# A change to a kernel

A Trainium2 kernel in raw Bass. Each change is traced through the code before it is run; then its result is given, and at the end why.

## The inputs

From the reference program:

~~~python
D_MODEL = 1024
BATCH = 1
SEQ = 256
DEPTH = 2
N_HEADS_MLA = 8
MLA_QK_NOPE = 64
MLA_QK_ROPE = 32
MLA_V = 64
MLA_Q_RANK = 768
MLA_KV_RANK = 256
MLA_QK = MLA_QK_NOPE + MLA_QK_ROPE
N_HEADS_SB = 8
SB_HEAD = 64
N_HEADS_MOBA = 8
MOBA_HEAD = 64
MOBA_BLOCK = 256
MOBA_TOPK = 3
MOBA_Q_CHUNK = 32
Q_BLOCK = 128
ROPE_THETA = 500000.0
PARTIAL_ROPE_DIM = MOBA_HEAD // 4
D_FF = 4 * D_MODEL
N_BRANCH = 3
EPS = 1e-6
NEG_INF = -1e30
W_MLA = N_HEADS_MLA * MLA_V
W_SB = N_HEADS_SB * SB_HEAD
W_MOBA = N_HEADS_MOBA * MOBA_HEAD
IN_SPLITS = (MLA_Q_RANK, MLA_KV_RANK, MLA_QK_ROPE, 3 * W_SB, 3 * W_MOBA, N_BRANCH * D_MODEL)
D_IN = sum(IN_SPLITS)
SPLIT_POINTS = [int(v) for v in np.cumsum(IN_SPLITS)[:-1]]
HEAD_DIM = 64
FOX_HEADS = 4
NSA_HEADS = 8
NSA_KV_GROUPS = 2
DIL_HEADS = 4
MIX_WIDTH = (FOX_HEADS + NSA_HEADS + DIL_HEADS) * HEAD_DIM
DIL_PATTERNS = ((128, 1), (512, 4), (2048, 16))
ROPE_DIM = HEAD_DIM // 4
CMP_BLOCK = 32
CMP_STRIDE = 16
CMP_HIDDEN = 4 * HEAD_DIM
def setup_inputs(seed=0):
    out = dict(first_inputs(seed))
    for name, value in second_inputs(seed + 1).items():
        if name != "x":
            out[name + "_2"] = value
    return out
def setup_inputs(seed=0):
    import zlib
    import numpy as np
    out = dict(_drawn_inputs(seed))
    spreads = {}
    factors = {'norm1_g': 4.941,
     'norm2_g': 2.817,
     'q_norm_g': 8.0,
     'kv_norm_g': 8.0,
     'b_nsa_gate_2': 22.605,
     'cmp_pos_k_2': 8.0,
     'conv_b_2': 5.143}
    for name, (base, spread) in spreads.items():
        noise = np.random.default_rng([zlib.crc32(name.encode()), seed]).standard_normal(out[name].shape)
        drawn = base * np.exp(spread * noise) if base else spread * noise
        out[name] = __import__('jax').numpy.asarray(drawn.astype(out[name].dtype))
    for name, factor in factors.items():
        out[name] = (out[name] * factor).astype(out[name].dtype)
    return out
~~~

## The kernel

This version passes the check below. Parts that the changes do not touch are left out, as marked.

~~~python
import contextlib
import itertools
import math
import numpy as np
import concourse.bass as bass
from concourse import mybir
F32 = mybir.dt.float32
F32R = mybir.dt.float32r
I32 = mybir.dt.int32
ACT = mybir.ActivationFunctionType
ALU = mybir.AluOpType
AX = mybir.AxisListType
P = 128
S, D, DEPTH = 256, 1024, 2
T = S // P
KD = D // P
# ... lines 17 to 20 left out
HD = 64
# ... lines 22 to 25 left out
ATT = QR + KVR + ROPE + 6 * NH * HD
# ... lines 27 to 29 left out
FF1 = 4 * D
ATT_W = 464
UQ_W = NH * QK // 2
FOX, NSA, GRP, DIL = 4, 8, 2, 4
# ... lines 34 to 40 left out
N_IN = DV + DIL * HD
IN2_W = N_IN // 6
assert KS <= 4 * IN2_W and NQ <= 2 * IN2_W and NQ + NSA * HD <= 3 * IN2_W and DQ <= 5 * IN2_W
CMP_L, CMP_ST, CMP_H = 32, 16, 256
NCMP = (S - CMP_L) // CMP_ST + 1
FF2 = 2816
CH = FF2 // P
PIECE = 1024
RAW, HIGH = 10, 4
QUARTERS = 4
# ... lines 51 to 83 left out
    after = np.where(i[None, :] > i[:, None], 0.0, NEG)
# ... lines 85 to 88 left out
        seen = ends[None, :] <= t * P + i[:, None]
        c[:, C_CMASK + t * NCMP:C_CMASK + (t + 1) * NCMP] = seen
        c[:, C_CADD + t * NCMP:C_CADD + (t + 1) * NCMP] = np.where(seen, 0.0, NEG)
    for at, rot in ((0, ROPE), (16, HD // 4), (24, HD // 4)):
# ... lines 93 to 95 left out
def two_blocks(nc, x_in, c_in, positions, w_ada, b_ada, norm1_g, norm2_g, w_in, q_norm_g, w_uq,
# ... lines 97 to 99 left out
               table, out, LAYERS1=DEPTH, LAYERS2=DEPTH):
    ctx = contextlib.ExitStack()
    with ctx:
        def sb(name, shape, dt=F32):
            return ctx.enter_context(nc.sbuf_tensor(name, shape, dt))
        def sem(name):
            return ctx.enter_context(nc.semaphore(name))
        shared = (
            ("featT", [P, KD, S]),
            ("oT", [P, 12, S]),
            ("kvm", [P, T, NH * (QK + HD)]),
# ... lines 111 to 125 stand in the diff
        pcol = sb("pcol", [P, 6, P])
        mod = sb("mod", [P, 32])
# ... lines 128 to 136 left out
        mx = sb("mx", [P, NSM, T])
        rs = sb("rs", [P, NSM, T])
# ... lines 139 to 144 stand in the diff
        qmla = proj[:, :, 0:QR]
        k_mla = kvm[:, :, 0:NH * QK].rearrange("p t (h e) -> p t h e", e=QK)
# ... lines 147 to 155 left out
        hid_parts = gates_r[:, :, :].rearrange("p t n -> p (t n)")[:, 2048:6144].rearrange("p (a b c s) -> p a b c s", a=2, b=2, c=4)
        def slots(of, *at):
# ... lines 158 to 163 stand in the diff
        c_tmp = tiny[:, 8:16]
        rope_t = sm[:, :, :].rearrange("p b n -> p (b n)")[:, 0:4 * 256].rearrange("p (a n) -> p a n", a=4)
# ... lines 166 to 189 left out
        banks = [ctx.enter_context(nc.psum_tensor(f"bank{n}", [P, 512], F32)) for n in range(8)]
# ... lines 191 to 195 left out
        for_act = Tiles("for_act", banks[0:2])
        for_dve = Tiles("for_dve", banks[2:6])
        outputs = Tiles("outputs", banks[6:8])
        piece_used = sem("piece_used")
# ... lines 200 to 207 left out
        bc_loaded = sem("bc_loaded")
        out_stored = sem("out_stored")
        act_chain, dve_chain, pool_chain = sem("act_chain"), sem("dve_chain"), sem("pool_chain")
# ... lines 211 to 220 left out
        scaled = sem("scaled")
# ... lines 222 to 234 left out
        conv_done = sem("conv_done")
        attention_out, gates_tile0 = [], []
        hid_split = sem("hid_split")
        in_2_tile0 = []
        deep_tile0 = []
        hid_tile0 = []
# ... lines 241 to 266 left out
        def put(it, spare=None, later=False):
# ... lines 268 to 295 left out
        def split(w, *cols, rows=(0, KD), per=2, beside=0, spare=None, later=False):
            pieces = [cols_piece(w, k0, k0 + per, *cols, split=True) for k0 in range(rows[0], rows[1], per)]
            split_units.append(pieces)
            for j, it in enumerate(pieces):
                put(it, spare[j] if spare else None, later)
                if beside == 4 or beside == 2 and j % 2:
                    ada_piece()
            return pieces
        def ada_order(l, first, last):
# ... lines 305 to 312 stand in the diff
        for l in range(LAYERS1):
            if l == 0:
# ... lines 315 to 321 left out
            for u in range(11):
                c0 = u * ATT_W if u < 9 else ATT + 512 * (u - 9)
                split(w_in[l], (c0, min(c0 + ATT_W, ATT) if u < 9 else c0 + 512), beside=IN_STEPS[u - 1] if u else 0,
                      spare=spare_1 if u == 0 else None)
# ... lines 326 to 343 left out
            more = l + 1 < LAYERS1
            ada_of_layer = ada_order(l + 1, 0, 4) if more else None
# ... lines 346 to 352 stand in the diff
                split(w_in_2[l], (IN2_W * u, IN2_W * u + IN2_W), spare=spare_2 if u == 0 else None)
            plain(*[cols_piece(w[l], k0, k0 + 4, (0, CMP_H)) for k0 in range(0, 16, 4) for w in (cw1_k, cw1_v)])
            for u in range(2):
                cols = slice(512 * u, 512 * u + 512)
# ... lines 357 to 361 left out
                plain(cols_piece(w, 0, 2, (cols.start, cols.stop)),
                      *[piece(2, 512, [(slice(0, HD), all_k, all_n, lower[:, j:j + 2, :]),
                                       (slice(HD, P), all_k, all_n, upper[:, j:j + 2, :])]) for j in (0, 2)],
                      cols_piece(w, 6, 8, (cols.start, cols.stop)))
# ... lines 366 to 373 stand in the diff
        def turn(src, rows, *dst, scale=1.0):
            return dict(src=src, rows=rows, dst=dst, scale=scale)
# ... lines 376 to 381 left out
        def whole(n, rows=P):
# ... lines 383 to 426 left out
            def more(self, s, k=1):
                key = s.name
                self.n[key] = self.n.get(key, 0) + k
                self.eng.wait_ge(s, self.n[key])
        @block.sync
        def _(sp):
            def row_load(tile, r0, vec, told):
                sp.dma_start(prow[r0:r0 + vec.shape[0] // P, tile, :], vec.rearrange("(r p) -> r p", p=P)).then_inc(told, 16)
# ... lines 435 to 440 left out
            def load(u):
                it = stream[u]
                if u >= RAW:
                    last = stream[u - RAW]
                    sp.wait_ge(used_by[last["reader"]], last["turn"])
                for ps, ks, ns, src in it["parts"]:
                    sp.dma_start(it["raw"][ps, ks, ns], src).then_inc(w_loaded[it["slot"]], 16)
            def broadcast_rows(*rows):
                for a, row in enumerate(rows):
                    sp.dma_start(rowbc[:, a, :], row.partition_broadcast(P)).then_inc(bc_loaded, 16)
# ... lines 451 to 454 left out
            for u in range(len(stream)):
# ... lines 456 to 465 left out
                if u - behind in ff1_at[-1:]:
                    sp.wait_ge(part_ready, PARTS1 * (LAYERS1 - 1) + 4)
# ... lines 468 to 473 left out
            for n in range(2 * T):
                t, cols = n // 2, slice(n % 2 * 512, n % 2 * 512 + 512)
                sp.wait_ge(part_ready, LAST_PART - (2 * T - 1 - n))
                sp.dma_start(out[0][t * P:(t + 1) * P, cols], x[:, t, cols]).then_inc(out_stored, 16)
# ... lines 478 to 482 left out
        def _(pool):
# ... lines 484 to 494 left out
            def rstd_parts(order):
                told = [0, 0]
                for t, hf in order:
                    seen.more(squares)
                    if hf == 0:
                        chain[0] += 1
                        told[t] = chain[0]
                        pool.tensor_scalar(stat[:, 4 + t:5 + t], stat[:, 2 * t:2 * t + 1], EPS, None, ALU.add).then_inc(pool_chain, 1)
                    else:
                        pool.wait_ge(pool_chain, told[t])
                        link(pool.tensor_tensor(stat[:, 6 + t:7 + t], stat[:, 2 * t + 1:2 * t + 2], stat[:, 4 + t:5 + t], ALU.add))
                        pool.tensor_tensor(stat[:, 8 + t:9 + t], stat[:, 6 + t:7 + t], half[:, 0:1], ALU.pow).then_inc(rstd_ready, 1)
# ... lines 507 to 515 left out
                pool.affine_select(out=blocks, in_=blocks, pattern=[[0, 2], [1, P]], compare_op=ALU.is_gt,
                                   fill=0.0, base=0, channel_multiplier=-1).then_inc(told, 1)
# ... lines 518 to 524 stand in the diff
                rstd(16, KVR)
                softmax_heads(mla_jobs)
                for h in range(NH):
                    seen.more(sb_raw)
# ... lines 529 to 542 stand in the diff
            made = {id(for_act): 0, id(for_dve): 0, id(outputs): 0}
            owed = []
            cut = iter(split_units)
            whole_units = iter(plain_units)
            def claim(ring_):
                n = made[id(ring_)]
                made[id(ring_)] = n + 1
                size = len(ring_.banks)
                if n >= size:
                    pe.wait_ge(ring_.read, n - size + 1)
                return ring_.banks[n % size], n + 1
            def mm(o, a, b, start=True, stop=True, full=None):
# ... lines 555 to 557 left out
                elif owed:
                    ins.then_inc(*owed.pop(0))
                return ins
            def flip(o, a, full=None):
# ... lines 562 to 565 left out
                elif owed:
                    ins.then_inc(*owed.pop(0))
# ... lines 568 to 571 left out
            def flip_tile(ready, t):
                seen.more(ready)
                for j, r in enumerate((for_act, for_dve)):
                    b, _n = claim(r)
                    for c in range(4):
                        f = 4 * j + c
                        flip(b[:, c * P:(c + 1) * P], wide[:, t, f * P:(f + 1) * P], r.full if c == 3 else None)
                fresh.update([(t, 0), (t, 4)])
# ... lines 580 to 585 left out
            def features(c, tiles):
                for t in tiles:
                    if (t, c - c % 4) in fresh:
                        fresh.discard((t, c - c % 4))
                        seen.more(feat_last if c >= 4 else feat_first)
            def next_quarters():
                unit = next(cut)
                waited = set()
                def get(j):
                    if j not in waited:
                        waited.add(j)
                        pe.wait_ge(low_ready, unit[j]["q"] + 1)
                    return unit[j]["high"], unit[j]["low"]
                return get, unit[0]["n"]
            def three(o, a, b, start, stop, full=None):
                mm(o, a[0], b[0], start, False)
                mm(o, a[0], b[1], False, False)
                mm(o, a[1], b[0], False, stop, full)
            def feature_parts(c, cols):
                return featT_r[:, c, cols], featL[:, c, cols]
# ... lines 606 to 632 left out
            def tokens_as_ready(second=None):
                get, n = next_quarters()
                for t, r in enumerate((outputs, for_dve)):
                    b, _n = claim(r)
                    for j in range(QUARTERS):
                        w = get(j)
                        for kk in range(2):
                            c = 2 * j + kk
                            features(c, [t])
                            three(b[:, 0:n], feature_parts(c, slice(t * P, t * P + P)), (w[0][:, kk, :], w[1][:, kk, :]),
                                  c == 0, c == KD - 1, r.full if c == KD - 1 else None)
                        if t == 0 and j == 0 and second is not None:
# ... lines 645 to 650 stand in the diff
                    for t in range(T):
                        b, _n = claim(outputs)
# ... lines 653 to 664 left out
            def channels(r, by_quarters):
                get, n = next_quarters()
# ... lines 667 to 702 left out
            def linear_pair(src, ready, flip_after):
                units = [next(whole_units) for _ in range(2)]
                k = sum(it["k"] for it in units[0])
                for t, r in enumerate((for_dve, outputs)):
                    for u, pieces in enumerate(units):
                        b, _n = claim(r)
                        c = 0
                        for i, it in enumerate(pieces):
# ... lines 711 to 713 left out
                            for kk in range(it["k"]):
                                mm(b[:, 0:512], src(c, t), w[:, kk, :], c == 0, c == k - 1,
                                   r.full if c == k - 1 else None)
# ... lines 717 to 742 stand in the diff
                    b, _n = claim(r)
                    for i, it in enumerate(items[j:j + 2]):
# ... lines 745 to 749 left out
                for r in (for_act, for_dve) if wait else ():
                    pe.wait_ge(r.read, made[id(r)])
            def softmax_heads(jobs, beside=None, after_scores=None):
                pt, out_bank = {}, None
                for i in range(len(jobs) + 3):
                    if beside is not None:
                        beside(i)
                    if i < len(jobs):
                        for hd in jobs[i]["heads"]:
                            b, _n = claim(for_dve)
# ... lines 760 to 770 left out
                    if i >= 3:
# ... lines 772 to 778 left out
                        pe.wait_ge(for_act.read, pt[i - 3, 1])
# ... lines 780 to 854 left out
            for l in range(LAYERS1):
                if l == 0:
# ... lines 857 to 859 left out
                    modulation_here(pe_ada[4:8])
# ... lines 861 to 870 stand in the diff
                    else:
# ... lines 872 to 905 left out
                for u in range(8):
# ... lines 907 to 916 stand in the diff
                    b, _n = claim(outputs)
                    for a, c0 in enumerate((KC, VC)):
# ... lines 919 to 925 stand in the diff
                        b, _n = claim(for_dve)
# ... lines 927 to 947 left out
                def compressed(i):
                    if i == 0:
                        pe.wait_ge(for_act.read, at_act[0])
# ... lines 951 to 953 left out
                    elif i == 1:
                        pe.wait_ge(for_act.read, at_act[0])
# ... lines 956 to 964 left out
                    elif i == 2:
                        pe.wait_ge(for_act.read, at_act[0])
# ... lines 967 to 981 left out
                    elif i == 7:
                        pe.wait_ge(for_act.read, at_act[0])
# ... lines 984 to 988 left out
                flip_tile(scaled, 1)
# ... lines 990 to 996 stand in the diff
            chain, got, sums_done = [0], [0], [0]
# ... lines 998 to 1001 left out
            def tile():
                n = got[0]
                got[0] += 1
                act.wait_ge(for_act.full, n + 1)
                return for_act.banks[n % 2]
            def read(ins):
                ins.then_inc(for_act.read, 1)
# ... lines 1009 to 1011 left out
            def highs(n):
                for _ in range(n):
                    it = next(cut)
                    if it["before"]:
                        act.wait_ge(piece_used, it["before"]["turn"])
                    act.wait_ge(w_loaded[it["slot"]], it["loaded"])
                    act.activation(it["high"], it["raw"], ACT.Copy).then_inc(high_ready, 1)
# ... lines 1019 to 1033 left out
            def square_parts(*order, wait=True):
                for t, hf in order:
                    if wait:
                        seen.more(part_ready)
                    square(x[:, t, hf * 512:hf * 512 + 512], t, hf)
            def square_banks(tile0, *order):
                for t, hf in order:
                    r = (for_dve, outputs)[t]
                    n = tile0[t] + hf
                    act.wait_ge(r.full, n + 1)
                    square(r.banks[n % len(r.banks)][:, :], t, hf)
                    bank_squares.append(sums_done[0])
            def high_features(t):
                cols = slice(t * P, (t + 1) * P)
                act.wait_ge(for_act.read, got[0])
                act.activation(featT_r[:, 0:4, cols], featF[:, 0:4, cols], ACT.Copy).then_inc(feat_high, 1)
            def features_out(gain=None, shift=None, parts=False, tiles=range(T)):
                for t in tiles:
                    b = tile()
                    if gain is None:
                        copy_out(featF[:, 0:4, t * P:(t + 1) * P], b[:, :].rearrange("p (c s) -> p c s", c=4))
                        if parts:
                            high_features(t)
                        continue
                    for f in range(4):
                        kw = dict(scale=gain[:, f:f + 1])
                        if shift is not None:
                            kw["bias"] = shift[:, f:f + 1]
                        dst = featF[:, f, :] if parts else lat(f)
                        ins = act.activation(dst[:, t * P:(t + 1) * P], b[:, f * P:(f + 1) * P],
                                             ACT.Identity if shift is not None else ACT.Copy, **kw)
                    read(ins)
                    if parts:
                        high_features(t)
# ... lines 1068 to 1106 left out
            def columns_out(tiles, rows):
# ... lines 1108 to 1111 left out
                act.sem_inc(for_act.read, 1)
# ... lines 1113 to 1119 left out
            def row_load(tile, r0, vec):
                act.dma_start(prow[r0:r0 + vec.shape[0] // P, tile, :], vec.rearrange("(r p) -> r p", p=P)).then_inc(late_loaded, 16)
# ... lines 1122 to 1142 left out
            act.activation(c_tmp, pcol[:, 0, 72:80], ACT.Exp, scale=-1.0).then_inc(c_exp, 1)
            act.wait_ge(x_loaded, 16 * T)
            square_parts(*IN_TURN, wait=False)
            late_loads()
            for l in range(LAYERS1):
                gain, shift = mod[:, 8:16], mod[:, 0:8]
                if l == 0:
                    seen.more(evac_dve)
                    features_out(gain, shift, True)
# ... lines 1152 to 1165 stand in the diff
                    n = min(ATT_W, ATT - c0)
                    copy_out(proj[:, 0, c0:c0 + n], b[:, 0:n])
                    if l == 0 and u == LATE_AT:
                        late_parameters()
                act.wait_ge(for_act.read, got[0])
# ... lines 1171 to 1186 left out
                act.wait_ge(for_act.read, got[0])
# ... lines 1188 to 1210 left out
                for u in range(16):
                    b = tile()
                    dst = hidT[:, 2 * u:2 * u + 2, :].rearrange("p c s -> p (c s)")
                    link(act.activation(dst, b[:, :], ACT.Relu))
                    read(act.activation(dst, dst, ACT.Square))
# ... lines 1216 to 1233 stand in the diff
                    if u == 2:
                        act.preload_act_table_set("natural_log_exp_and_others")
# ... lines 1236 to 1240 left out
                act.wait_ge(for_act.read, got[0])
# ... lines 1242 to 1307 left out
                seen.more(conv_done, 2)
                tile0 = deep_tile0[LAYERS1 + 2 * l + 1]
# ... lines 1310 to 1321 stand in the diff
            seen = Seen(dve)
            chain = [0]
# ... lines 1324 to 1328 left out
            def tile(r):
                n = got.get(id(r), 0)
                got[id(r)] = n + 1
                dve.wait_ge(r.full, n + 1)
                return r.banks[n % len(r.banks)]
            def read(r, ins):
                ins.then_inc(r.read, 1)
            def stored(r):
                dve.wait_ge(r.read, got[id(r)])
            def scale_tokens(tiles=range(T)):
                for t in tiles:
                    seen.more(rstd_ready)
                    dve.tensor_scalar(wide[:, t, :], x[:, t, :], stat[:, 8 + t:9 + t], None, ALU.mult).then_inc(scaled, 1)
# ... lines 1342 to 1345 left out
            def split_unit(between=None):
                for j, it in enumerate(next(cut)):
                    split_quarter(it)
                    if between is not None:
                        between(j)
            begun = []
            def first_quarters(n):
                if n and not begun:
# ... lines 1354 to 1363 stand in the diff
            def split_tokens(t):
                cols = slice(t * P, (t + 1) * P)
# ... lines 1366 to 1371 left out
            def features_out(gain=None, shift=None, parts=False, tiles=range(T)):
                for t in tiles:
                    cols = slice(t * P, (t + 1) * P)
# ... lines 1375 to 1413 left out
            def some_steps(n):
                return lambda j: ada_step() if n == 4 or n == 2 and j % 2 else None
# ... lines 1416 to 1497 left out
            def stick_heads(beside, fill):
                z = {}
                for i in range(NH // 2 + 3):
# ... lines 1501 to 1503 left out
                    if i < NH // 2:
                        for h in (2 * i, 2 * i + 1):
                            z[h] = tile(for_dve)
                            seen.more(sb_log)
                            dve.scalar_tensor_tensor(out=sm[:, h % NSM, :], in0=z[h][:, 0:3 * P], scalar=0.0,
                                                     in1=pT[:, h % NPT, :], op0=ALU.max, op1=ALU.add).then_inc(sb_raw, 1)
# ... lines 1510 to 1550 left out
            def gated(l, g, k, r, t, hf):
                b = tile(r)
                cols = slice(hf * 512, hf * 512 + 512)
                tm = wide[:, 1, 512 * (k % 2):512 * (k % 2) + 512]
                read(r, dve.tensor_tensor(tm, b[:, :], rowbc[:, g, cols], ALU.mult))
                stored(r)
                dve.tensor_tensor(x[:, t, cols], x[:, t, cols], tm, ALU.add).then_inc(part_ready, 1)
            def final_norm(t):
                seen.more(rstd_ready)
                for hf in range(2):
# ... lines 1561 to 1566 stand in the diff
                    for half_ in range(2):
# ... lines 1568 to 1576 left out
                    first_quarters(2)
# ... lines 1578 to 1594 stand in the diff
                    c0 = u * ATT_W
# ... lines 1596 to 1614 left out
                for t in range(T):
                    dve.tensor_scalar(wide[:, t, 0:QR], proj[:, t, 0:QR], stat[:, 14 + t:15 + t], None, ALU.mult)
                    dve.tensor_scalar(wide[:, t, QR:D], proj[:, t, QR:QR + KVR], stat[:, 18 + t:19 + t], None, ALU.mult)\
                       .then_inc(scaled, 1)
# ... lines 1619 to 1696 left out
                first_quarters(1)
# ... lines 1698 to 1704 stand in the diff
                    split_unit(some_steps(FF_STEPS[l][u]))
# ... lines 1706 to 1722 stand in the diff
                r = (for_dve, outputs)[t]
                for hf in range(2):
                    b = tile(r)
                    cols = slice(hf * 512, hf * 512 + 512)
# ... lines 1727 to 1729 left out
            def normed(t):
                seen.more(rstd_ready)
                dve.sem_inc((for_dve, outputs)[t].read, 2)
                for hf in range(2):
                    cols = slice(hf * 512, hf * 512 + 512)
                    dve.scalar_tensor_tensor(out=x[:, t, cols], in0=wide[:, t, cols], scalar=stat[:, 8 + t:9 + t],
                                             in1=x[:, t, cols], op0=ALU.mult, op1=ALU.add).then_inc(part_ready, 1)
            for l in range(LAYERS2):
                fv = lambda a: fox[:, a, :].rearrange("p (t h) -> p t h", t=T)
# ... lines 1739 to 1746 stand in the diff
                        rope(v[:, :, :, 0:8], v[:, :, :, 8:16], 24, 8, (0, T, GRP))
# ... lines 1748 to 1771 left out
                    if u == 5:
                        stored_units(5)
                        for base in (KS, KW):
                            v = proj2[:, :, base:base + GRP * HD].rearrange("p t (h e) -> p t h e", e=HD)
# ... lines 1776 to 1784 stand in the diff
                        b = tile(for_dve)
# ... lines 1786 to 1792 left out
                        for g in range(GRP):
                            rows = slice(HD * g, HD * g + HD)
# ... lines 1795 to 1850 left out
                normed(1)
# ... lines 1852 to 1858 stand in the diff
                        split_unit()
# ... lines 1860 to 1878 left out
                    if j >= 1:
                        m = (j - 1) % 2
# ... lines 1881 to 1902 stand in the diff
         "kv_norm_g", "w_ukv", "w_o_mla", "w_o_sb", "w_o_moba", "w_out", "w_ff1", "w_ff2", "final_norm_g",
# ... lines 1904 to 1906 left out
def kernel(**inputs):
# ... lines 1908 to 1911 left out
    for name in NAMES:
        a = np.ascontiguousarray(inputs[name])
        arrays[f"in_{name}"] = a
        args.append(nc.dram_tensor(f"in_{name}", a.shape, mybir.dt.from_np(a.dtype), kind="ExternalInput").ap())
    table = constants()
    arrays["table"] = table
    args.append(nc.dram_tensor("table", table.shape, F32, kind="ExternalInput").ap())
    args.append(nc.dram_tensor("out_0", (1, S, D), F32, kind="ExternalOutput").ap())
# ... lines 1920 to 1922 left out
~~~

## The check

Each version is built for the chip and then run in the instruction-level simulator with its race detector on. The run must end, and the outputs must be finite and agree with the reference within bounds. A version can fail by a data race, a semaphore race, a deadlock, NaN or inf, wrong values, a read of memory that it has not written, or a refusal by the build. The simulator fills memory that was never written with NaN and refuses most reads of bytes that still belong to an earlier tile.

## Change 1, to the kernel above

~~~diff
--- before.py
+++ after.py
@@ -111,15 +111,15 @@
             ("pT", [P, NPT, 3 * P]),
             ("sm", [P, NSM, 3 * P]),
             ("gates", [P, T, 3 * D]),
+            ("big", [P, 1, 33 * S]),
             ("ring", [P, RAW, PIECE]))
         with contextlib.ExitStack() as first:
-            featT, oT, kvm, pT, sm, gates, ring = [first.enter_context(nc.sbuf_tensor(n, shape, F32)) for n, shape in shared]
-        featT_r, oT_r, kvm_r, pT_r, sm_r, gates_r, ring_r = [sb(n + "_r", shape, F32R) for n, shape in shared]
+            featT, oT, kvm, pT, sm, gates, big, ring = [first.enter_context(nc.sbuf_tensor(n, shape, F32)) for n, shape in shared]
+        featT_r, oT_r, kvm_r, pT_r, sm_r, gates_r, big_r, ring_r = [sb(n + "_r", shape, F32R) for n, shape in shared]
         high = sb("high", [P, HIGH, PIECE], F32R)
         cst = sb("cst", [P, C_N])
         x = sb("x", [P, T, D])
         wide = sb("wide", [P, T, D])
-        big = sb("big", [P, 33 * S])
         qz = sb("qz", [P, 12, S])
         ada = sb("ada", [P, 2, 512])
         rowbc = sb("rowbc", [P, 2, D])
@@ -139,6 +139,7 @@
         half = sb("half", [P, T])
         fox = sb("fox", [P, 3, T * FOX])
         gn = sb("gn", [P, 2, T * 3 * NSA])
+        big = big[:, 0, :]
         proj = big[:, 0:T * ATT].rearrange("p (t n) -> p t n", t=T)
         proj2 = big[:, 0:T * N_IN].rearrange("p (t n) -> p t n", t=T)
         hidT = big[:, 0:32 * S].rearrange("p (c s) -> p c s", s=S)
@@ -158,6 +159,8 @@
             v = of[:, :, :].rearrange("p a b -> p (a b)")
             return [v[:, n:n + PIECE] for n in at]
         spare_1 = slots(kvm_r, 0, PIECE) + slots(sm_r, PIECE) + slots(pT_r, 0)
+        spare_ff = slots(big_r, 0, PIECE, 2 * PIECE, 3 * PIECE)
+        spare_down = slots(big_r, 0, PIECE, CH * S, CH * S + PIECE)
         spare_2 = slots(gates_r, 0, PIECE) + slots(sm_r, PIECE) + slots(pT_r, 0)
         spare_gates = slots(oT_r, 8 * S) + slots(kvm_r, PIECE) + slots(gates_r, 5 * PIECE) + [None]
         c_act = tiny[:, 0:8]
@@ -305,8 +308,9 @@
             for u in range(first, last):
                 for k0 in range(0, KD, 2):
                     yield cols_piece(w_ada[l], k0, k0 + 2, (512 * u, 512 * u + 512), reader="dve")
-        IN_STEPS = [4, 4] + [2] * 8
-        IN_OUT = {1: 4, 2: 5, 4: 6, 6: 7, 8: 8, 10: 9}
+        IN_STEPS = [0, 4, 4, 4] + [2] * 6
+        IN_OUT = {2: 4, 3: 5, 4: 6, 6: 7, 8: 8, 10: 9}
+        FF_UNITS, DOWN_UNITS = [4] * 8, [4, 4, 4, 2, 4, 4]
         FF_STEPS = [[4, 2, 2, 2, 2, 2, 2, 0], [0] * 8]
         FF_OUT = [{0: (0, 11), 1: (1, 0), 3: (1, 1), 5: (1, 2), 7: (1, 3)}, {0: (1, 11)}]
         layer1_at, ff1_at, layer2_at = [], [], []
@@ -346,7 +350,7 @@
             for u in range(8):
                 split(w_ff1[l], (512 * u, 512 * u + 512), beside=FF_STEPS[l][u - 1] if u else 0)
             for u in range(8):
-                split(w_ff2[l], (0, D), rows=(4 * u, 4 * u + 4), per=1)
+                split(w_ff2[l], (0, D), rows=(4 * u, 4 * u + 4), per=1, spare=spare_ff if u == 7 else None)
         for l in range(LAYERS2):
             layer2_at.append(len(stream))
             for u in range(6):
@@ -366,8 +370,9 @@
             for j in range(CH // 2):
                 a0, b0 = 256 * j, FF2 + 256 * j
                 split(w_up[l], (a0, a0 + 256), (b0, b0 + 256))
-            for k0 in range(0, CH, 4):
-                split(w_down[l], (0, D), rows=(k0, min(k0 + 4, CH)), per=1)
+            for u, k0 in enumerate(itertools.accumulate(DOWN_UNITS[:-1], initial=0)):
+                split(w_down[l], (0, D), rows=(k0, k0 + DOWN_UNITS[u]), per=1,
+                      spare=spare_down if u == len(DOWN_UNITS) - 1 else None)
         MLA_FILL, MOBA_FILL = {1: 4, 4: 4}, {1: 2, 3: 4}
         SB_BEFORE_SUMS, SB_BEHIND_SUMS = {1: 2}, {2: 4, 4: 4}
         used_by = {"pe": piece_used, "dve": ada_used}
@@ -518,7 +523,6 @@
             pool.memset(qz[:, :, :], 0.0).then_inc(zeroed, 1)
             IN_TURN, BY_HALVES = ((0, 0), (0, 1), (1, 0), (1, 1)), ((0, 0), (1, 0), (0, 1), (1, 1))
             IN_TURN_TWICE = ((0, 0), (0, 1)) * 2 + ((1, 0), (1, 1)) * 2
-            TWICE = ((0, 0), (0, 1), (1, 0), (0, 0), (0, 1), (1, 1), (1, 0), (1, 1))
             for l in range(LAYERS1):
                 rstd_parts(IN_TURN)
                 rstd(12, QR)
@@ -529,14 +533,14 @@
                     diagonal(sm[:, h % NSM, :], sb_keep)
                 softmax_heads(moba_jobs)
                 rstd_parts(BY_HALVES)
-            rstd_parts(TWICE)
+            rstd_parts(IN_TURN_TWICE)
             for l in range(LAYERS2):
                 pool.wait_ge(part_ready, x1 + PARTS2 * l)
                 pool.memset(vcm, 0.0).then_inc(zeroed, 1)
                 pool.memset(pcT, 0.0).then_inc(zeroed, 1)
                 softmax_heads(second_jobs)
                 rstd_parts(IN_TURN_TWICE)
-                rstd_parts(TWICE if l + 1 < LAYERS2 else IN_TURN)
+                rstd_parts(IN_TURN_TWICE if l + 1 < LAYERS2 else IN_TURN)
         @block.tensor
         def _(pe):
             seen = Seen(pe)
@@ -645,6 +649,22 @@
                             flip_tile(second, 1)
                         if t:
                             owed.append((piece_used, 1))
+            def two_as_ready(second, flip_at):
+                units = [next_quarters() for _ in range(2)]
+                for t, u, r in ((0, 0, for_dve), (0, 1, outputs), (1, 0, for_dve), (1, 1, for_dve)):
+                    get, n = units[u]
+                    b, _n = claim(r)
+                    for j in range(QUARTERS):
+                        if t == 0 and u == 1 and j == flip_at:
+                            flip_tile(second, 1)
+                        w = get(j)
+                        for kk in range(2):
+                            c = 2 * j + kk
+                            features(c, [t])
+                            three(b[:, 0:n], feature_parts(c, slice(t * P, t * P + P)), (w[0][:, kk, :], w[1][:, kk, :]),
+                                  c == 0, c == KD - 1, r.full if c == KD - 1 else None)
+                        if t:
+                            owed.append((piece_used, 1))
             def gate_quarters():
                 for _ in range(4):
                     get, n = next_quarters()
@@ -717,26 +737,40 @@
                                 c += 1
                             if t:
                                 owed.append((piece_used, 1))
-            def linear_deep(chunks):
+            def linear_deep(sizes, ready=None, flip_at=0):
                 owner = [for_dve, for_dve, outputs, outputs]
                 deep_tile0.append((made[id(for_dve)], made[id(outputs)]))
                 open_ = [claim(r)[0] for r in owner]
-                for c0 in range(0, chunks, 4):
-                    get, _n = next_quarters()
+                gets = [next_quarters()[0] for _ in sizes]
+                first = list(itertools.accumulate(sizes, initial=0))
+                chunks, tail = first[-1], len(sizes) - 2
+                def step(u, i, kk):
+                    t, cols = i // 2, slice(i % 2 * 512, i % 2 * 512 + 512)
+                    w = gets[u](kk)
+                    h = [hid_parts[:, u % 2, part, kk, t * P:(t + 1) * P] for part in range(2)]
+                    c = first[u] + kk
+                    three(open_[i][:, :], h, (w[0][:, 0, cols], w[1][:, 0, cols]), c == 0, c == chunks - 1,
+                          owner[i].full if c == chunks - 1 else None)
+                    if i == 3:
+                        owed.append((piece_used, 1))
+                for u in range(tail):
                     seen.more(hid_split)
-                    k = min(4, chunks - c0)
-                    last_unit = c0 + k == chunks
-                    steps = [(i, kk) for i in range(4) for kk in range(k)] if last_unit else \
-                        [(i, kk) for kk in range(k) for i in range(4)]
-                    for i, kk in steps:
-                        t, cols = i // 2, slice(i % 2 * 512, i % 2 * 512 + 512)
-                        w = get(kk)
-                        h = [hid_parts[:, c0 // 4 % 2, part, kk, t * P:(t + 1) * P] for part in range(2)]
-                        last = c0 + kk == chunks - 1
-                        three(open_[i][:, :], h, (w[0][:, 0, cols], w[1][:, 0, cols]), c0 + kk == 0, last,
-                              owner[i].full if last else None)
-                        if i == 3:
-                            owed.append((piece_used, 1))
+                    for kk in range(sizes[u]):
+                        for i in range(4):
+                            step(u, i, kk)
+                for t in range(T):
+                    if t == 0:
+                        seen.more(hid_split)
+                    for kk in range(sizes[tail]):
+                        for i in (2 * t, 2 * t + 1):
+                            step(tail, i, kk)
+                    if t == 0:
+                        seen.more(hid_split)
+                    for i in (2 * t, 2 * t + 1):
+                        if ready is not None and i == 2 + flip_at:
+                            flip_tile(ready, 0)
+                        for kk in range(sizes[tail + 1]):
+                            step(tail + 1, i, kk)
             def turns(items, beside=None, wait=True):
                 for j in range(0, len(items), 2):
                     r = (for_act, for_dve)[j // 2 % 2]
@@ -861,10 +895,9 @@
                     modulation(1, outputs)
                     tokens_as_ready()
                 else:
-                    flip_tile(scaled, 0)
-                    tokens_as_ready(scaled)
+                    two_as_ready(scaled, 1)
                 for u in range(11):
-                    if u == 0:
+                    if u < (2 if l else 1):
                         pass
                     elif u < 9:
                         tokens_by_quarters((for_act, for_dve))
@@ -907,10 +940,9 @@
                     channels(for_act, False)
                     if u in FF_OUT[l]:
                         modulation(FF_OUT[l][u][1])
-                linear_deep(FF1 // P)
+                linear_deep(FF_UNITS, scaled, 0 if l + 1 < LAYERS1 else 1)
             for l in range(LAYERS2):
-                flip_tile(scaled, 0)
-                tokens_as_ready(scaled)
+                two_as_ready(scaled, 2)
                 in_2_tile0.append(made[id(for_act)])
                 def blocks_turned():
                     seen.more(ready_dve)
@@ -919,7 +951,7 @@
                         for t in range(T):
                             flip(b[:, (2 * a + t) * P:(2 * a + t + 1) * P], proj2[:, t, c0:c0 + P],
                                  outputs.full if a and t else None)
-                for u in range(1, 6):
+                for u in range(2, 6):
                     tokens_by_quarters((for_act, for_dve), blocks_turned if u == 4 else None)
                     if u == 4:
                         seen.more(fox_lf)
@@ -990,7 +1022,7 @@
                 conv_tile0.append(made[id(for_dve)])
                 for j in range(CH // 2):
                     channels(for_dve, True)
-                linear_deep(CH)
+                linear_deep(DOWN_UNITS, scaled if l + 1 < LAYERS2 else None, 1)
         @block.scalar
         def _(act):
             seen = Seen(act)
@@ -1152,14 +1184,19 @@
                     seen.more(evac_dve)
                     highs(4)
                 else:
-                    square_parts((0, 0), (0, 1), (1, 0))
+                    highs(2)
+                    square_parts((0, 0), (0, 1))
+                    highs(2)
                     seen.more(evac_dve)
                     features_out(gain, shift, True, [0])
+                    square_parts((1, 0))
+                    highs(1)
                     square_parts((1, 1))
+                    highs(3)
                     features_out(gain, shift, True, [1])
-                for u in range(9):
+                for u in range(1 if l else 0, 9):
                     highs(4)
-                    if u == 0:
+                    if u < (2 if l else 1):
                         continue
                     b = tile()
                     c0 = u * ATT_W
@@ -1216,18 +1253,21 @@
                     if u % 2 == 0:
                         highs(4)
                 highs(4 * 7)
-                highs(4)
-            square_parts((0, 0), (0, 1), (1, 0))
+            highs(2)
             square_parts((0, 0), (0, 1))
-            square_parts((1, 1))
+            square_parts((0, 0), (0, 1))
+            highs(2)
             features_out(pcol[:, 2, 88:96], None, True, [0])
             square_parts((1, 0), (1, 1))
+            highs(2)
+            square_parts((1, 0), (1, 1))
+            highs(2)
             features_out(pcol[:, 2, 88:96], None, True, [1])
             for l in range(LAYERS2):
-                for u in range(6):
+                for u in range(1, 6):
                     if u < 5:
                         highs(4)
-                    if u == 0:
+                    if u == 1:
                         continue
                     b = tile()
                     copy_out(proj2[:, 0, u * IN2_W:(u + 1) * IN2_W], b[:, 0:IN2_W])
@@ -1310,12 +1350,15 @@
                 if l + 1 == LAYERS2:
                     square_banks(tile0, *IN_TURN)
                     continue
-                highs(4)
-                square_banks(tile0, (0, 0), (0, 1), (1, 0))
+                highs(2)
+                square_banks(tile0, (0, 0), (0, 1))
                 square_parts((0, 0), (0, 1))
-                square_banks(tile0, (1, 1))
+                highs(2)
                 features_out(pcol[:, 3 + l, 88:96], None, True, [0])
+                square_banks(tile0, (1, 0), (1, 1))
+                highs(2)
                 square_parts((1, 0), (1, 1))
+                highs(2)
                 features_out(pcol[:, 3 + l, 88:96], None, True, [1])
         @block.vector
         def _(dve):
@@ -1354,10 +1397,10 @@
                     begun.extend(next(cut))
                 for _ in range(n):
                     split_quarter(begun.pop(0))
-            def split_hidden(c0, chunks, made_by, count):
-                dve.wait_ge(made_by, count)
-                n = min(4, chunks - c0)
-                high_, low_ = [hid_parts[:, c0 // 4 % 2, part, 0:n, :] for part in range(2)]
+            def split_hidden(sizes, u, made_by, count0):
+                c0, n = sum(sizes[:u]), sizes[u]
+                dve.wait_ge(made_by, count0 + (c0 + n) // 2)
+                high_, low_ = [hid_parts[:, u % 2, part, 0:n, :] for part in range(2)]
                 src = hidT[:, c0:c0 + n, :]
                 link(dve.tensor_copy(high_, src))
                 dve.tensor_tensor(low_, src, high_.bitcast(F32), ALU.subtract).then_inc(hid_split, 1)
@@ -1561,6 +1604,9 @@
                     cols = slice(hf * 512, hf * 512 + 512)
                     dve.scalar_tensor_tensor(out=x[:, t, cols], in0=x[:, t, cols], scalar=stat[:, 8 + t:9 + t],
                                              in1=rowbc[:, 0, cols], op0=ALU.mult, op1=ALU.mult).then_inc(part_ready, 1)
+            def in_out(r, t, u):
+                b = tile(r)
+                read(r, dve.tensor_copy(proj[:, t, u * ATT_W:(u + 1) * ATT_W], b[:, 0:ATT_W]))
             for l in range(LAYERS1):
                 gain, shift = mod[:, 8:16], mod[:, 0:8]
                 if l == 0:
@@ -1578,17 +1624,29 @@
                     features_out(gain, shift, True, [1])
                     first_quarters(2)
                 else:
-                    for k, (r, t, hf) in enumerate(((for_dve, 0, 0), (for_dve, 0, 1), (outputs, 1, 0))):
-                        gated(l - 1, 1, k, r, t, hf)
+                    first_quarters(2)
+                    gated(l - 1, 1, 0, for_dve, 0, 0)
+                    gated(l - 1, 1, 1, for_dve, 0, 1)
+                    first_quarters(1)
                     scale_tokens([0])
+                    first_quarters(1)
+                    features_out(gain, shift, True, [0])
+                    gated(l - 1, 1, 2, outputs, 1, 0)
                     gated(l - 1, 1, 3, outputs, 1, 1)
-                    features_out(gain, shift, True, [0])
+                    first_quarters(2)
                     scale_tokens([1])
+                    first_quarters(2)
+                    in_out(for_dve, 0, 0)
                     features_out(gain, shift, True, [1])
                 def beside(u):
-                    if u < 14:
-                        split_unit(some_steps(IN_STEPS[u]))
-                for u in range(9):
+                    split_unit(some_steps(IN_STEPS[u]))
+                if l:
+                    in_out(outputs, 0, 1)
+                    beside(1)
+                    in_out(for_dve, 1, 0)
+                    seen.more(bc_loaded, 32)
+                    in_out(for_dve, 1, 1)
+                for u in range(2 if l else 0, 9):
                     beside(u)
                     if l == 0 and u == LATE_AT - 1:
                         cast_positions()
@@ -1698,7 +1756,7 @@
                 features_out(mod[:, 24:32], mod[:, 16:24], True)
                 first_quarters(2)
                 def hidden(g):
-                    split_hidden(4 * g, FF1 // P, for_act.read, hid_tile0[l] + 2 * g + 2)
+                    split_hidden(FF_UNITS, g, for_act.read, hid_tile0[l])
                 for u in range(8):
                     if u == 7:
                         hidden(0)
@@ -1706,17 +1764,27 @@
                     if u in FF_OUT[l]:
                         modulation_out(*FF_OUT[l][u])
                 for g in range(1, 8):
-                    split_unit(lambda j: hidden(g) if j == 0 else None)
-                split_unit()
-            for k, (r, t, hf) in enumerate(((for_dve, 0, 0), (for_dve, 0, 1), (outputs, 1, 0))):
-                gated(LAYERS1 - 1, 1, k, r, t, hf)
+                    split_unit(lambda j: hidden(g) if j == (3 if g == 7 else 0) else None)
+            def in_2_out(r, t, u):
+                b = tile(r)
+                read(r, dve.tensor_copy(proj2[:, t, u * IN2_W:(u + 1) * IN2_W], b[:, 0:IN2_W]))
+            first_quarters(2)
+            gated(LAYERS1 - 1, 1, 0, for_dve, 0, 0)
+            gated(LAYERS1 - 1, 1, 1, for_dve, 0, 1)
             seen.more(bc_loaded, 16)
             final_norm(0)
+            first_quarters(1)
+            scale_tokens([0])
+            first_quarters(1)
+            features_out(pcol[:, 2, 88:96], None, True, [0])
+            gated(LAYERS1 - 1, 1, 2, outputs, 1, 0)
             gated(LAYERS1 - 1, 1, 3, outputs, 1, 1)
-            scale_tokens([0])
+            first_quarters(1)
             final_norm(1)
-            features_out(pcol[:, 2, 88:96], None, True, [0])
+            first_quarters(1)
             scale_tokens([1])
+            first_quarters(2)
+            in_2_out(for_dve, 0, 0)
             features_out(pcol[:, 2, 88:96], None, True, [1])
             squared = iter(bank_squares)
             def products(g, t):
@@ -1739,8 +1807,12 @@
                 def stored_units(n):
                     stored(outputs)
                     stored(for_dve)
-                    dve.wait_ge(for_act.read, in_2_tile0[l] + n - 1)
-                for u in range(6):
+                    dve.wait_ge(for_act.read, in_2_tile0[l] + n - 2)
+                in_2_out(outputs, 0, 1)
+                split_unit()
+                in_2_out(for_dve, 1, 0)
+                in_2_out(for_dve, 1, 1)
+                for u in range(2, 6):
                     if u == 4:
                         stored_units(4)
                         v = proj2[:, :, KC:KC + GRP * HD].rearrange("p t (h e) -> p t h e", e=HD)
@@ -1776,9 +1848,6 @@
                             rope(v[:, :, :, 0:8], v[:, :, :, 8:16], 24, 8, (0, T, GRP))
                         dve.tensor_tensor(gn[:, 0, :].rearrange("p (t n) -> p t n", t=T), proj2[:, :, NG:NG + 3 * NSA],
                                           small[:, l, FOX:].unsqueeze(1).to_broadcast([P, T, 3 * NSA]), ALU.add).then_inc(nsa_in, 1)
-                    if u == 0:
-                        b = tile(outputs)
-                        read(outputs, dve.tensor_copy(proj2[:, 0, 0:IN2_W], b[:, 0:IN2_W]))
                     b = tile(for_dve)
                     read(for_dve, dve.tensor_copy(proj2[:, 1, u * IN2_W:(u + 1) * IN2_W], b[:, 0:IN2_W]))
                     if u == 4:
@@ -1852,7 +1921,7 @@
                 scale_tokens([1])
                 features_out(pcol[:, 2 + l, 96:104], None, True, [1])
                 def hidden(g):
-                    split_hidden(4 * g, CH, conv_done, CH // 2 * l + min(2 * g + 2, CH // 2))
+                    split_hidden(DOWN_UNITS, g, conv_done, CH // 2 * l)
                 w0c, w1c = pcol[:, 2 + l, 0:44], pcol[:, 2 + l, 44:88]
                 for j in range(CH // 2 + 1):
                     if j < CH // 2 - 1:
@@ -1881,22 +1950,29 @@
                         seen.more(silu_out)
                         dst = hidT[:, 2 * (j - 1):2 * j, :].rearrange("p c s -> p (c s)")
                         dve.tensor_tensor(dst, cv[:, m, 0, :], cv[:, m, 1, :], ALU.mult).then_inc(conv_done, 1)
-                for g in range(1, (CH + 3) // 4):
-                    split_unit(lambda j: hidden(g) if j == 0 else None)
+                for g in range(1, len(DOWN_UNITS)):
+                    at = {4: 2, 5: 3}.get(g, 0)
+                    split_unit(lambda j: hidden(g) if j == at else None)
                 if l + 1 == LAYERS2:
                     products(1, 0)
                     normed(0)
                     products(1, 1)
                     normed(1)
                     continue
-                split_unit()
+                first_quarters(2)
                 products(1, 0)
                 normed(0)
+                first_quarters(1)
                 scale_tokens([0])
+                first_quarters(1)
+                features_out(pcol[:, 3 + l, 88:96], None, True, [0])
                 products(1, 1)
+                first_quarters(1)
                 normed(1)
-                features_out(pcol[:, 3 + l, 88:96], None, True, [0])
+                first_quarters(1)
                 scale_tokens([1])
+                first_quarters(2)
+                in_2_out(for_dve, 0, 0)
                 features_out(pcol[:, 3 + l, 88:96], None, True, [1])
     return nc
 NAMES = ["x", "c", "positions", "w_ada", "b_ada", "norm1_g", "norm2_g", "w_in", "q_norm_g", "w_uq",
~~~

### Trace

1. Hunks in order.
- `big` becomes a shared F32/F32R pair `[P,1,33*S]`, then a 2-D view.
- `spare_ff` and `spare_down` are slots in `big_r`.
- `IN_STEPS`, `IN_OUT`, `FF_UNITS` and `DOWN_UNITS` are set; the last w_ff2 and w_down units get the spares.
- Pool: `TWICE` becomes `IN_TURN_TWICE`.
- PE: `two_as_ready` is new. `linear_deep` takes sizes, interleaves its last two units and flips tile 0 inside. Loop starts move.
- ACT: the highs are regrouped around squares and features.
- DVE: `split_hidden` takes sizes, `in_out`/`in_2_out` are new, `first_quarters` is spread out, and `stored_units` uses n-2.

2. Space and names. `big` keeps 33*256 floats and is only moved. `spare_ff` ends at 4096. `spare_down` ends at 22*256+2048 = 7680, below 8448. `slots` flattens "p a b", which fits the three dims of `big_r`. The later `big = big[:, 0, :]` leaves `proj`, `proj2` and `hidT` at the same bytes. The high piece is written by an ACT Copy under the F32R name and read by PE under it.

3. Count of highs. With l=1, ACT makes 2+2+1+3 = 8 quarters (units 0 and 1), and `range(1, 9)` then gives units 2 to 9. Before, a trailing 4 plus nine units gave 0 to 9. For l=0, `highs(4)` plus `range(0, 9)` is unchanged. Second part: 8 quarters, then u=1..4 make units 2 to 5. DVE with l=1: `first_quarters` 2+1+1 and 2+2 give units 0 and 1, `beside(1)` is unit 2, and u=2..8 are units 3 to 9. In the second part the explicit `split_unit()` replaces the old u=1 trip. The counts agree.

4. Ada steps. The old `IN_STEPS` sum is 8+16 = 24; the new one is 12+12 = 24. `split` uses `IN_STEPS[u-1]`, so unit 2 carries the first four pieces, unit 3 eight, unit 4 twelve, and units 6, 8 and 10 carry 16, 20 and 24. This matches `IN_OUT = {2:4, 3:5, 4:6, 6:7, 8:8, 10:9}`.

5. Could ACT overwrite `hidT` before DVE has split it? The FF unit 7 highs cover chunks 0 to 15. With four high slots, unit 6 quarter 3 waits on `it["before"]`, which is unit 5 quarter 3, and ACT does unit 7 after it. PE used unit 5 only after six `hid_split`, so `hidden(0..5)` were done. For the down projection, slots 0 and PIECE cover chunks 0 to 7. Unit 4 quarter 1 waits for unit 2 quarter 3, which means three splits, chunks 0 to 11. Closed. Other owners of floats 5632 to 7680 would be in lines left out.

6. Are `hid_parts` overwritten too early, now that the last unit has the spares? `hidden(7)` reuses buffer 1 from unit 5. It follows the unit 7 quarter 3 split, which needs a high made after ACT waited for unit 5 quarter 3. In the down projection `hidden(4)` reuses unit 2's buffer and runs after quarter 2 of unit 4, past the wait for unit 2 quarter 3 in quarter 1. `hidden(5)` reuses unit 3's buffer; ACT made unit 4 quarter 3 after unit 3 quarter 1 was used. `hidden(3)` follows unit 3 quarter 0, which waits for unit 2 quarter 0, so unit 1 is finished. Split counts are 8 and 6; PE waits `tail` times plus two, also 8 and 6.

7. `split_hidden` waits on (c0+n)//2. FF gives 2, 4, ... 16. Down gives 2, 4, 6, 7, 9, 11, and `CH // 2` is 11.

8. Can the flip inside `linear_deep` deadlock? For l=0 it stands before i=2 of unit 7. Number unit 6 quarter 0 as 0: unit 7 is 4 to 7, next unit 0 is 8 to 11, unit 1 is 12 to 15. The last unit 6 release is still in `owed`, so quarters up to 2 are free and loads reach index 12 (ten raw slots). `scaled` needs `gated` 0 and 1 (banks 0 and 1 are complete: tile 0 ran both tail units), ACT squares after `highs(2)`, and three quarters of unit 0, at most index 10. It proceeds. For the last layer `final_norm(0)` comes first; Pool's `IN_TURN_TWICE` serves tile 0 twice, as ACT does. `flip` then pops the owed release.

9. `two_as_ready` and its rings. PE claims of `for_dve` from index a: linear a, a+1; flip 0 a+2; (0,0) a+3; flip 1 a+4; (1,0) a+5; (1,1) a+6. DVE reads: gated twice, features 0, `in_out(for_dve,0,0)`, features 1, (1,0), (1,1). Same order. Claim a+4 needs bank a read, done by gated or `normed(0)`. Claim a+6 needs features 0. The `outputs` claim for (0,1) needs the first of the two linear banks read, by gated 2 or by `normed(1)`'s `sem_inc`. Both precede `scale_tokens([1])`.

10. Does tile 1's scale depend on a quarter that PE holds back? In the second layers `scale_tokens([1])` follows unit 1 quarters 0 and 1, indices 12 and 13, needing 2 and 3 used. PE has passed them. Quarters 2 and 3 need unit 7 quarters 0 and 1, released at i=3 or just after. Unit 1's high slots need the tail unit used, also passed. `two_as_ready` holds 8 raw slots of 10. Unit 2's highs wait for unit 1, used in trip (1,1), which does not depend on unit 2. No cycle.

11. Orders over ACT, Pool and DVE. ACT squares at the end of part one: tile 0 twice, then tile 1 twice. DVE's `part_ready` order is gated 0, 1, final 0, gated 2, 3, final 1. For later layers: banks (0,*), parts (0,*), banks (1,*), parts (1,*), as `products`/`normed` run. `for` l=1 the single `IN_TURN` matches.

12. Scratch. `gated` uses `wide[:, 1]`. PE flips `wide[:, 0]` while gated 2 and 3 write tile 1, and `scale_tokens([1])` follows both, so no overlap. `in_out` writes `proj` over the spare highs only after `full` from a later matmul; the Trainium skill (TensorE page) states that matmuls start and complete in program order.

13. `stored_units` with n-2: unit 1 tile 0 went from ACT to DVE, and `stored(for_dve)` and `stored(outputs)` cover it. ACT's first tile is unit 2, so n=4 means two reads. It agrees.

14. `seen.more(bc_loaded, 32)` for l=1 replaces a wait that would stand in the skipped trips u=0 or 1. Those lines, and SP's position of the broadcasts among the loads, are left out. If SP waits on `part_ready` before unit 1 is loaded, `first_quarters` ahead of `normed(1)` could stall. Nothing printed shows that.

15. Weighing: the counts, ring orders and buffer reuse all close. The riskiest new access is the last unit's highs written into `big`; it closes by `act.wait_ge(piece_used, it["before"]["turn"])` on the preceding unit. The residue is the unseen SP and `bc_loaded` lines, where a hang would be the first failure. The forecast is a pass.

Verdict before the run: it passes the check (chance of passing: 74 in 100).

### Result

The version passed the check. It also gave the right result on a Trainium2 chip.

## Why change 1 passed

A near version failed with a data race:

~~~text
RaceCondition: Single-core race (core 0)
WRITE(gates_r) without proper synchronization with prior op READ(gates_r) which is PE instruction #6663, but this WRITE is only synchronized with PE instructions through #6659.
Prior Instruction I-9654 :  PE Matmult out=[dt.float32@bank3_set:[[512, 128], [1, 512]]] in=[dt.float32r@ring_r_set+5632:[[10240, 128], [1, 512]], dt.float32r@gates_r_set+2816:[[6144, 128], [1, 128]]] start_tensor_calc=False stop_tensor_calc=False tile_size=(128, 128) tile_position=(0, 0) 
[cut]
~~~

From that version to this one:

~~~diff
--- before.py
+++ after.py
@@ -1951,6 +1951,7 @@
                         dst = hidT[:, 2 * (j - 1):2 * j, :].rearrange("p c s -> p (c s)")
                         dve.tensor_tensor(dst, cv[:, m, 0, :], cv[:, m, 1, :], ALU.mult).then_inc(conv_done, 1)
-                for g in range(1, (CH + 3) // 4):
-                    split_unit(lambda j: hidden(g) if j == (3 if g == len(DOWN_UNITS) - 1 else 0) else None)
+                for g in range(1, len(DOWN_UNITS)):
+                    at = {4: 2, 5: 3}.get(g, 0)
+                    split_unit(lambda j: hidden(g) if j == at else None)
                 if l + 1 == LAYERS2:
                     products(1, 0)
~~~

The easiest place to break is `hidden(4)` in the down projection. `hid_parts[:, u % 2, ...]` has two buffers, so unit 4 overwrites unit 2's. No wait guards that directly. The order comes from the high slots: ACT does `act.wait_ge(piece_used, it["before"]["turn"])`, and `HIGH = 4`. In `DOWN_UNITS` unit 3 has only two quarters. Quarter 0 of unit 4 therefore waits only for unit 2 quarter 2, and quarter 1 for unit 2 quarter 3. `at = {4: 2, 5: 3}.get(g, 0)` puts `hidden(4)` after quarter 2, past both waits.

The near version ran it after quarter 0. Its message fits. `gates_r_set+2816` is 768 floats past 2048: buffer 0, high part, `kk` 3, token tile 0. The read #6663 is the second matmul of a `three` on bank3, so #6659 is likely the first matmul of `kk` 3, which carries the owed release of quarter 2. The cut message does not name the writer; it is likely the copy in `split_hidden`.

The old code had four quarters in every unit but the last, so `j == 0` already implied that unit g-2 was finished. The rule, that one engine's overwrite must be synchronized with another engine's last read, is the checker's as its message states it; the slot distance comes from the code.

The trace in hindsight. The forecast was right. Step 6 decided it: "`hidden(4)` reuses unit 2's buffer and runs after quarter 2 of unit 4, past the wait for unit 2 quarter 3 in quarter 1" is the exact order that the near version lacked. Step 15 ranked the writes into `big` as riskier, but step 6 had closed the real one. Recounted: splits 8 and 6, waits 2, 4, 6, 7, 9, 11, and 24 ada steps. Step 14 rested on left-out lines, as did the end of step 5 on floats 5632 to 7680; the simulator pass and the chip's right result settle both for this version.

To carry over. When units that share a double buffer become unequal in size, recount which earlier piece each slot wait reaches: a short unit shifts that wait, and a write that was safe after the first piece may need a later one.
